# A change to a kernel

A Trainium2 kernel in raw Bass. Each change is traced through the code before it is run; then its result is given, and at the end why.

## The inputs

From the reference program:

~~~python
D_MODEL = 1024
BATCH = 1
SEQ = 1024
DEPTH = 1
DEC_BATCH = 8
DEC_SEQ = 1
PAST_LEN = 8192
PAGE_SIZE = 128
N_META = 16
RET_HEADS = 4
RET_HEAD_DIM = 128
RET_W = RET_HEADS * RET_HEAD_DIM
CONV_CH = D_MODEL - RET_W
CONV_WIDTH = 31
CHUNK = 128
ROPE_BASE = 10000.0
D_FF = ((8 * D_MODEL // 3 + 255) // 256) * 256
IN_COLS = 4 * RET_W + 2 * CONV_CH
EPS = 1e-6
kernel_name = "hymba_retnet_conformer_decode_step"
_drawn_inputs = setup_inputs
def setup_inputs(seed: int = 0) -> dict:
    key = jax.random.key(seed)
    ks = jax.random.split(key, 20)
    f32 = jnp.float32
    nrm = lambda k, shape, s: jax.random.normal(k, shape, f32) * s
    gain = lambda k: 1.0 + nrm(k, (DEPTH, D_MODEL), 0.05)
    return {
        "x_prompt": nrm(ks[0], (BATCH, SEQ, D_MODEL), 1.0),
        "x_sample": nrm(ks[1], (DEC_BATCH, DEC_SEQ, D_MODEL), 1.0),
        "state_ret": nrm(ks[2], (DEPTH, DEC_BATCH, RET_HEADS, RET_HEAD_DIM, RET_HEAD_DIM), 0.1),
        "state_conv": nrm(ks[3], (DEPTH, DEC_BATCH, CONV_WIDTH - 1, CONV_CH), 0.5),
        "meta_tokens": nrm(ks[4], (N_META, D_MODEL), 1.0),
        "norm_mix_pre": gain(ks[5]),
        "norm_mix_post": gain(ks[6]),
        "norm_ffn_pre": gain(ks[7]),
        "norm_ffn_post": gain(ks[8]),
        "w_in": nrm(ks[9], (DEPTH, D_MODEL, IN_COLS), D_MODEL ** -0.5),
        "conv_w": nrm(ks[10], (DEPTH, CONV_WIDTH, CONV_CH), CONV_WIDTH ** -0.5),
        "conv_b": nrm(ks[11], (DEPTH, CONV_CH), 0.02),
        "conv_ln_g": 1.0 + nrm(ks[12], (DEPTH, CONV_CH), 0.05),
        "conv_ln_b": nrm(ks[13], (DEPTH, CONV_CH), 0.02),
        "w_out": nrm(ks[14], (DEPTH, RET_W + CONV_CH, D_MODEL), (RET_W + CONV_CH) ** -0.5),
        "w_ffn_in": nrm(ks[15], (DEPTH, D_MODEL, 2 * D_FF), D_MODEL ** -0.5),
        "w_ffn_out": nrm(ks[16], (DEPTH, D_FF, D_MODEL), D_FF ** -0.5),
    }
def setup_inputs(seed=0):
    import zlib
    import numpy as np
    out = dict(_drawn_inputs(seed))
    spreads = {}
    factors = {'conv_ln_b': 4.899}
    for name, (base, spread) in spreads.items():
        noise = np.random.default_rng([zlib.crc32(name.encode()), seed]).standard_normal(out[name].shape)
        drawn = base * np.exp(spread * noise) if base else spread * noise
        out[name] = __import__('jax').numpy.asarray(drawn.astype(out[name].dtype))
    for name, factor in factors.items():
        out[name] = (out[name] * factor).astype(out[name].dtype)
    return out
~~~

## The kernel

This version passes the check below. Parts that the changes do not touch are left out, as marked.

~~~python
from contextlib import ExitStack
import concourse.bass as bass
from concourse import mybir
ALU = mybir.AluOpType
ACT = mybir.ActivationFunctionType
AX_X = mybir.AxisListType.X
F32 = mybir.dt.float32
F32R = mybir.dt.float32r
P = 128
D = 1024
SEQ = 1024
META = 16
NS = 8
# ... lines 14 to 18 left out
CW = 31
# ... lines 20 to 25 left out
T_OUT = SEQ + NS
TILES = SEQ // P
# ... lines 28 to 36 left out
SLOTS = 4
FRAW = 3
HALF = T_OUT // 2
# ... lines 40 to 54 left out
N_IN = 24
N_OUT = 8
TAPS = (CT - 1) * CW
OUT_TILES = [(i * P, P) for i in range(TILES)] + [(SEQ, NS)]
MIX_PRODUCTS = {8: (-7, -6, -5), 9: (-4, -3), 10: (-2, -1)}
OPERAND = (0, 4, 2, 3, 5, 1, 6)
LAST_ORDER = (5, 7, 3, 4, 6, 1, 8, 0, 2)
# ... lines 62 to 73 left out
def build(nc, x_prompt, x_sample, state_ret, state_conv, meta, n_mix_pre, n_mix_post, n_ffn_pre,
          n_ffn_post, w_in, conv_w, conv_b, ln_g, ln_b, w_out, w_ffn_in, w_ffn_out,
          tab, tab_mask, tab_rope,
          y_prompt, y_sample, ret_prompt, conv_prompt, ret_sample, conv_sample):
    ctx = ExitStack()
    with ctx:
        def at(name, shape, off, dt=F32):
            return nc.alloc_sbuf_tensor_at(name, shape, dt, offset=off)
        def sem(name):
            return ctx.enter_context(nc.semaphore(name))
        A = (nc.sbuf_base + 31) // 32 * 32
        half_in, half_out = KT * T_IN * 4, KT * T_OUT * 4
        B = A + 2 * half_in
        C = B + 2 * half_in
        CTAIL = C + SLOTS * 4096 + SLOTS * 8192
# ... lines 89 to 97 left out
        x1_f = [at("x1_f0", [P, 28, P], x1_at[1][0]),
                at("x1_f1", [P, 28, P], B + 4 * tile_b + 2 * T_OUT * 4 - 12 * P * 4)]
# ... lines 100 to 110 left out
        o_last = at("o_last", [P, 9, D], A)
# ... lines 112 to 123 left out
        w_keep = [at(f"w_keep{i}", [P, 2, D // 2], B + 4 * tile_b + SLOTS * T_OUT * 4 + i * 4096, F32R)
                  for i in range(KEEP)]
        ffn_acc = at("ffn_acc", [P, KT, T_OUT], B + 4 * tile_b)
# ... lines 127 to 129 left out
        act_lo = at("act_lo", [P, 4, HALF], B + 2 * T_OUT * 4, F32R)
        x0_at = B + 4 * tile_b + KT * T_OUT * 4
# ... lines 132 to 157 left out
        h_fin = [at(f"h_fin{t}", [P, D], CTAIL + 4096 * t if t < 5 else x0_at + 4096 * (t - 5)) for t in range(9)]
# ... lines 159 to 193 left out
        s_tab, s_tab2, s_x, s_misc, s_gpre = sem("tables_in"), sem("rotation_and_mask_in"), [sem(f"x_in{t}") for t in range(9)], sem("misc_in"), sem("gain_pre_then_gain_last_in")
        s_nh = sem("neg_half_set_then_u_pad_zeroed_then_gain_diagonal_built")
        s_ss, s_var, s_rstd, s_xs, s_xT, s_xhi, s_xlo = (sem(n) for n in (
            "x_then_ffn_sumsq", "x_then_ffn_var", "x_then_ffn_rstd", "x_scaled", "x_transposed_then_ffn_gained", "xn_hi_done", "xn_lo_done"))
        s_cwT, s_cw, s_scT, s_sp = (sem(n) for n in (
            "convw_transposed", "convw_copied", "sconv_transposed", "sample_conv_products"))
        raw_in = [sem(f"raw_in{r}") for r in range(SLOTS)]
        s_whi, s_wlo = sem("w_hi_done"), sem("w_lo_done")
        s_job = sem("in_job_done")
        s_ab, s_t1, s_vg = sem("ab_evacuated"), sem("qk_times_cos"), sem("vg_evacuated")
        s_glu, s_sw, s_rot = sem("glu_done"), sem("qk_swapped"), sem("qk_rotated")
        s_sws = sem("swapped_times_sin")
        s_kTt = sem("k_transposed")
        s_tap, s_ptap, s_pprod = sem("conv_tap_done"), sem("tile0_tap_summed"), sem("tile0_tap_product")
        s_ysd = sem("sample_conv_done")
        s_smT, s_smc, s_vs, s_vm, s_km = (sem(n) for n in (
            "small_rows_transposed", "conv_rows_copied", "v_sample_done", "v_meta_done", "k_meta_done"))
        s_vTt, s_S, s_vtok, s_ktok, s_st, s_O, s_kv, s_R, s_sq, s_red, s_ovar, s_orstd, s_on, s_oT, s_ret, s_rhi, s_rlo = (
            sem(n) for n in ("v_transposed", "scores_done", "v_tok_done", "k_tok_done", "scores_masked", "o_done",
                             "kv_done", "R_done", "o_squared", "o_sumsq", "o_var", "o_rstd", "o_normed",
                             "oT_done", "ret_out", "ret_hi", "ret_lo"))
        s_kcol, s_sgam, s_vbd = (sem(n) for n in (
            "k_sample_scaled", "state_decayed", "state_updated"))
        s_vout, s_vb = sem("v_sample_out"), [sem(f"v_sample_rows{r}") for r in range(2)]
        s_rp, s_cpout, s_csout = sem("ret_prompt_out"), sem("conv_prompt_out"), sem("conv_sample_out")
        s_yT, s_bn, s_lvar, s_lrstd, s_nm, s_yn, s_ynT, s_cs, s_chi, s_clo = (sem(n) for n in (
            "y_transposed", "bn_stats_and_aggr", "ln_var", "ln_rstd", "ln_shift", "y_normed",
            "yn_transposed", "conv_out", "conv_hi", "conv_lo"))
        s_state = [sem(f"state_in_then_out{i}") for i in range(H)]
        s_os, s_qsp, s_ossq, s_osvar, s_osr, s_osn, s_osb, s_osg, s_oshi, s_oslo = (
            sem(n) for n in ("os_done", "sample_q_spread", "os_sumsq", "os_var", "os_rstd", "os_normed", "os_back", "os_gated",
                             "os_hi", "os_lo"))
        s_wojob, s_wo = sem("out_job_done"), sem("out_evacuated")
        s_gains = sem("gains_in")
        s_h_in = [sem(f"h_in{r}") for r in range(3)]
        s_mT, s_mss, s_mvar, s_mr, s_mg, s_h, s_hss, s_hvar, s_hr, s_hs, s_hT, s_fhi, s_flo = (sem(n) for n in (
            "mix_transposed", "mix_sumsq", "mix_var", "mix_rstd", "mix_scaled", "h_done", "h_sumsq", "h_var",
            "h_rstd", "h_scaled", "h_transposed", "xf_hi_done", "xf_lo_done"))
        s_xa, s_xs32, s_xs14, s_shi, s_slo = (sem(n) for n in (
            "x_first_half_copied", "x_sums_3_2", "x_sums_1_4", "x_sums_hi", "x_sums_lo"))
        s_spill = [sem(f"h_spilled{r}") for r in range(3)]
        s_ysmp = sem("ffn_samples_copied")
        s_tail = sem("h_back_in")
        fraw_in = [sem(f"ffn_raw_in{r}") for r in range(FRAW)]
        s_T, s_ohi, s_olo, s_asum, s_plo = (sem(n) for n in (
            "ffn_w_sums", "ffn_w_hi", "ffn_w_lo", "ffn_act_sums", "ffn_w_lo_pool"))
        s_pd, s_s1, s_s2, s_s3, s_c21, s_sgb, s_c22, s_p2, s_sga, s_c12, s_p1 = (sem(n) for n in (
# ... lines 241 to 252 stand in the diff
            return TILE_ORDER.index(t)
        def pairs_before(t):
            return 0 if t < 2 else 1 if t == TILES else t // 2 + 1
        def mix_pair(t):
            return MIX_PAIR[t]
        def mix_group(i):
            return mix[0][:, :, :, 2 * P:2 * P + NS] if i == SAMPLES else mix[i][:, :, :, 0:2 * P]
        def mix_sources(i):
            return slice(META + MIX_TILES[i][0] * P, META + MIX_TILES[i][1] * P)
        def mixT(r):
            return qT[:, r // 2, META + r % 2 * (2 * P):META + (r % 2 + 1) * (2 * P)]
        def tok_jobs(t):
            return N_OUT + t - 1
        def subs_of(first, k):
            return (0, 1) if not first or k >= 7 else (0,) if k < 0 else (1,)
        def products(g, k, s, first):
            return k + 8 if first and k < 7 else 28 * g + 2 * k + s + 1
        def splits(g, k):
            return k + 8 if k < 0 else 18 * g + 1 + k
        def hi_splits(g, k):
            return k + 8 if k < 0 else 21 * g + 1 + k
        def w_ops_at(k, first, last):
            if first:
                return (k + AHEAD,) if k >= 7 else ()
            return (k + AHEAD,) if k + AHEAD < (14 if last else 20) else ()
        def lo_ready(eng, g, k, first=False):
            if k == 20:
                eng.wait_ge(s_plo, 3 * g + 1)
            elif k in (0, 1) and not first:
                eng.wait_ge(s_plo, 3 * g - 1 + k)
            else:
                eng.wait_ge(s_olo, splits(g, k))
        def part_of(k):
            if k < 0:
                return 0, k + 7
            e, p = divmod(k, 7)
            return e, DOWN_P[p] if e == 2 else p
        def raw_pair(e):
            return ((0, 1), (2, 0), (1, 2))[e]
        def tile_order(j):
            return (0, 2, 3, 1) if j == 6 else (0, 1, 2, 3)
# ... lines 294 to 296 left out
        def side(first):
            return ffn_acc[:, 0, HALF:T_OUT] if first else x_side
        def gate_1(first):
            return ffn_acc[:, 1, HALF:T_OUT] if first else e_sg[:, :]
        def sub_cols(s):
            return slice(s * SUBW[0], s * SUBW[0] + SUBW[s])
# ... lines 303 to 330 left out
        def x_block(t):
            if t < 4:
                c = slice(t // 2 * P, t // 2 * P + P)
                return x0_hi[:, :, c], x0_lo[:, :, c], x0_sum[:, :, c]
            if t < TILES:
# ... lines 336 to 338 left out
        def x_rows(t, src, first=True):
            if t < TILES:
# ... lines 341 to 365 left out
        def conv_cols(k):
            return slice(META + (k - 1) * P, META + k * P)
# ... lines 368 to 378 left out
        def _(sp):
# ... lines 380 to 389 left out
            def load_unit(r, cols, done):
                sp.wait_ge(s_wlo, done)
                sp.dma_start(raw[:, r, :].rearrange("p (k n) -> p k n", k=KT), cols).then_inc(raw_in[r], 16)
# ... lines 393 to 433 left out
                sp.wait_ge(s_job, 3 * N_IN - SLOTS + r + 1)
                sp.dma_start(wo_raw[:, r, :].rearrange("p (k n) -> p k n", k=KT),
                             w_out_v[:, :, r * P:(r + 1) * P]).then_inc(raw_in[r], 16)
            sp.wait_ge(s_vbd, NS)
            for i in range(H):
                sp.dma_start(ret_sample[0, :, i].rearrange("b d e -> d b e"), state_sb[:, i]).then_inc(s_state[i], 16)
            sp.wait_ge(s_state[3], 32)
            sp.wait_ge(s_os, SLOTS)
            load_unit(3, w_out_v[:, :, 3 * P:4 * P], N_IN + SLOTS)
            for r in range(3):
                sp.wait_ge(s_state[r], 32)
                sp.wait_ge(s_whi, N_IN + r + 1)
                load_unit(r, w_out_v[:, :, (SLOTS + r) * P:(SLOTS + r + 1) * P], N_IN)
            sp.wait_ge(s_R, TILES + 1)
            sp.dma_start(ret_prompt[0, 0].rearrange("h d e -> d h e"), R[:, TILES % 2]).then_inc(s_rp, 16)
            load_unit(3, w_out_v[:, :, 7 * P:8 * P], N_IN + 2 * SLOTS)
            sp.wait_ge(s_clo, len(CONV_ORDER))
            sp.wait_ge(s_rlo, len(MIX_TILES))
            sp.wait_ge(s_oslo, 1)
            sp.wait_ge(s_rp, 16)
            sp.dma_start(gain_mp[:, :], n_mix_post[0:1, :].to_broadcast([P, D])).then_inc(s_gains, 16)
            sp.dma_start(gain_fp[:, :], n_ffn_pre[0:1, :].to_broadcast([P, D])).then_inc(s_gains, 16)
            def load_h(o):
                t = TILE_ORDER[o]
                c0, n = OUT_TILES[t]
                src = x_prompt[0, c0:c0 + n, :] if t < TILES else x_sample[:, 0, :]
                sp.dma_start(h[o % 3][0:n, :], src).then_inc(s_h_in[o % 3], 16)
            def load_gate_up(slot, g, e, up):
                sp.dma_start(f_raw[:, slot, :].rearrange("p (k n) -> p k n", k=KT),
                             w_gu_v[:, :, bass.ds(g * (2 * P) + (e * P + up * DFF), P)]).then_inc(fraw_in[slot], 16)
            def load_down(slot, g, e):
                sp.dma_start(f_raw[:, slot, :],
                             w_ffn_out[0, bass.ds(g * (2 * P) + e * P, P), :]).then_inc(fraw_in[slot], 16)
            def load_down_half(slot, g, mh):
                sp.dma_start(f_raw[:, slot, :].rearrange("p (e n) -> p e n", e=2),
                             w_ffn_out[0, bass.ds(g * (2 * P), 2 * P), mh * (D // 2):(mh + 1) * (D // 2)].rearrange(
                                 "(e p) n -> p e n", p=P)).then_inc(fraw_in[slot], 16)
            sp.wait_ge(s_mT, 2)
            for o in range(3):
                load_h(o)
            load_gate_up(0, 0, 0, 0)
            load_gate_up(1, 0, 0, 1)
# ... lines 476 to 482 stand in the diff
                    load_h(o + 2)
            def ffn_loads(g, first=False, last=False):
                if not first:
                    sp.wait_ge(s_olo, splits(g - 1, 13))
                    load_gate_up(0, g, 0, 0)
                    sp.wait_ge(s_olo, splits(g - 1, 19))
                    load_gate_up(2, g, 1, 0)
                    sp.wait_ge(s_plo, 3 * g - 2)
                    load_gate_up(1, g, 0, 1)
                    sp.wait_ge(s_olo, splits(g, 5))
                    load_gate_up(0, g, 1, 1)
                    sp.wait_ge(s_olo, splits(g, 6))
                    if last:
                        load_down(1, g, 0)
                    else:
                        load_down_half(1, g, 0)
                else:
                    sp.wait_ge(s_olo, splits(0, 6))
                    load_gate_up(2, 0, 1, 0)
                    load_gate_up(0, 0, 1, 1)
                    load_down_half(1, 0, 0)
                sp.wait_ge(s_olo, splits(g, 12))
                if last:
                    load_down(2, g, 1)
                else:
                    load_down_half(2, g, 1)
            ffn_loads(0, first=True)
            with sp.Fori(1, NG - 1) as g:
                ffn_loads(g)
            ffn_loads(NG - 1, last=True)
            sp.wait_ge(s_pd, 28 * NG)
# ... lines 514 to 538 stand in the diff
            sp.wait_ge(s_cpout, 16)
            sp.wait_ge(s_csout, 32)
        @block.gpsimd
        def _(pool):
            g = nc.gpsimd
            def power(dst, src, wait, count, done):
                pool.wait_ge(wait, count)
                g.tensor_tensor(dst, src, nhalf[0:src.shape[0], 0:src.shape[1]], ALU.pow).then_inc(done, 1)
            g.memset(nhalf[:, :], -0.5).then_inc(s_nh, 1)
            g.memset(u[:, :, 0:UPAD], 0.0).then_inc(s_nh, 1)
            pool.wait_ge(s_nh, 1)
            for t in range(9):
                n = rows_of(t)
                power(st[0:n, 20 + t:21 + t], st[0:n, 10 + t:11 + t], s_var, t + 1, s_rstd)
                if t == 3:
                    pool.wait_ge(s_whi, 1)
                    g.tensor_tensor(w_lo[:, 0, :], raw[:, 0, :], w_hi[:, 0, :].bitcast(F32),
                                    ALU.subtract).then_inc(s_wlo, 1)
            def pool_tap(k):
                pool.wait_ge(s_pprod, k + 1)
                if k >= 2:
                    pool.wait_ge(s_ptap, k - 1)
                dst = u[:, 0, META:META + SEQ] if k == CW - 1 else cacc[:, 1, :]
                g.tensor_tensor(dst, cacc[:, 1, :], tapp[:, k % 2, :], ALU.add).then_inc(s_ptap, 1)
            for k in range(1, 18):
                pool_tap(k)
            pool.wait_ge(s_tab2, 2 * 16)
            for j in range(24):
                un, c = divmod(j, 3)
                c0, n = unit_chunks(8 + un)[c]
                dst = (qT if un < H else kT)[:, un % H, c0:c0 + n]
                sw = swp[:, j % 2, 0:n]
                pool.wait_ge(s_sw, 2 * (j + 1))
                g.tensor_tensor(sw, sw, rope[:, 1, c0:c0 + n], ALU.mult).then_inc(s_sws, 1)
                pool.wait_ge(s_sws, j + 1)
                pool.wait_ge(s_t1, CREDIT_AB + j + 1)
                g.tensor_tensor(dst, rc[:, j % 2, 0:n], sw, ALU.add).then_inc(s_rot, 1)
                if j % 2:
                    pool_tap(18 + j // 2)
            pool_tap(CW - 1)
            def ln_power(k):
                m = conv_rows(k)
                q = 80 + 3 * (k % 2)
# ... lines 582 to 599 left out
            for n in range(TILES):
# ... lines 601 to 609 left out
            def mix_power(o):
                n = OUT_TILES[TILE_ORDER[o]][1]
                power(st[0:n, 114 + o:115 + o], st[0:n, 105 + o:106 + o], s_mvar, o + 1, s_mr)
            def h_power(o):
                n = OUT_TILES[TILE_ORDER[o]][1]
                power(st[0:n, 141 + o:142 + o], st[0:n, 132 + o:133 + o], s_hvar, o + 1, s_hr)
            def x_sum_1(t):
                _, _, xs = x_block(t)
                pool.wait_ge(s_xs32, 2 * pairs_before(t) + 2)
                g.tensor_tensor(xs[:, 20:24], xs[:, 16:20], x_a[:, 0:4, 0:4 if t == TILES else P],
                                ALU.add).then_inc(s_xs14, 1)
            def x_sum_4(t):
                _, _, xs = x_block(t)
                pool.wait_ge(s_xs32, 2 * pairs_before(t) + 2)
                g.tensor_tensor(xs[:, 24:28], x_a[:, 4:8, 0:4 if t == TILES else P], xs[:, 16:20],
# ... lines 625 to 630 left out
            def first_sum(i):
# ... lines 632 to 636 left out
                elif i == 1:
                    pool.wait_ge(fraw_in[0], 16)
                    pool.wait_ge(s_T, 1)
                    g.tensor_tensor(t2, t3, gate[:, 0:half], ALU.add).then_inc(s_T, 1)
# ... lines 641 to 645 left out
            def w_sums(gg, e):
# ... lines 647 to 658 left out
                g.tensor_tensor(t2, t3, gate[:, 0:half], ALU.add).then_inc(s_T, 1)
# ... lines 660 to 685 left out
            def act_sum_5(gg, first):
                pool.wait_ge(s_p2, 4 * gg + 4)
                g.tensor_tensor(side(first), side(first), e_s3[:, :], ALU.add).then_inc(s_asum, 1)
# ... lines 689 to 697 left out
            def h_add(o):
                n = OUT_TILES[TILE_ORDER[o]][1]
                pool.wait_ge(s_mg, o + 1)
                pool.wait_ge(s_h_in[o % 3], 16 * (o // 3 + 1))
                g.tensor_tensor(h[o % 3][0:n, :], h[o % 3][0:n, :], m_sc[0:n, :], ALU.add).then_inc(s_h, 1)
# ... lines 703 to 730 left out
            x_sum_4(3)
            h_add(6)
            h_power(6)
            mix_power(7)
            x_sum_1(5)
            x_sum_4(5)
            h_add(7)
            h_power(7)
            mix_power(8)
            h_add(8)
            h_power(8)
            x_sum_1(7)
            x_sum_4(7)
            def ffn_group(gg, first=False):
                w_sums(gg, 1)
                act_lo_of(gg, 1, 0, e_s2[:, :])
                act_sum_3(gg, first)
                pool.wait_ge(s_asum, 4 * gg + 1)
                act_lo_of(gg, 2, 1, x_diff)
                w_sums(gg, 2)
                act_sum_4(gg)
                act_lo_of(gg, 3, 3, e_s3[:, :])
                pool.wait_ge(s_asum, 4 * gg + 2)
                act_lo_of(gg, 4, 2, x_diff)
                act_sum_5(gg, first)
                act_1(gg, first)
                act_sum_6(gg)
                w_op_lo(gg, 20)
                pool.wait_ge(s_asum, 4 * gg + 4)
                act_lo_of(gg, 5, 0, side(first))
                act_lo_of(gg, 6, 2, x_diff)
                w_sums(gg + 1, 0)
            ffn_group(0, first=True)
            with pool.Fori(1, NG - 1) as i:
                ffn_group(i)
            w_sums(NG - 1, 1)
            act_lo_of(NG - 1, 1, 1, e_s3[:, :])
            act_lo_of(NG - 1, 2, 0, e_s2[:, :])
            act_lo_of(NG - 1, 3, 3, e_s3[:, :])
            act_lo_of(NG - 1, 4, 2, e_s2[:, :])
            def out_power(o):
                n, q = OUT_TILES[LAST_ORDER[o]][1], 96 + 3 * o
# ... lines 773 to 782 stand in the diff
            out_power(0)
            for o in range(5):
# ... lines 785 to 793 stand in the diff
            act.dma_start(x_st[0:META, 0, :], meta[:, :]).then_inc(s_x[0], 16)
            act.dma_start(x_st[META:META + NS, 0, :], x_sample[:, 0, :]).then_inc(s_x[0], 16)
            act.sem_inc(s_ab, CREDIT_AB)
            act.sem_inc(s_vg, CREDIT_AB)
            act.sem_inc(s_wo, CREDIT_AB)
            def x_square(t):
                n = rows_of(t)
                act.wait_ge(s_x[t], 32 if t == 0 else 16)
                if t >= 1:
                    act.wait_ge(s_ss, t)
                s.activation(junk0[0:n, :], x_st[0:n, t, :], ACT.Square,
                             accum_out=st[0:n, t:t + 1]).then_inc(s_ss, 1)
            def x_hi(t):
                act.wait_ge(s_xT, t + 1)
                src = ps2[:, x_pair(t), :].rearrange("p (k n) -> p k n", k=KT)
                if t == 0:
                    s.copy(xn_hi[:, :, 0:META], src[:, :, 0:META])
                    s.copy(xn_hi[:, :, META + SEQ:T_IN], src[:, :, META:META + NS]).then_inc(s_xhi, 1)
                else:
                    c0 = META + (t - 1) * P
                    s.copy(xn_hi[:, :, c0:c0 + P], src).then_inc(s_xhi, 1)
            def w_split_hi(n):
                src = wo_raw if N_IN <= n < N_IN + 3 else raw
                dst = w2_hi if n >= N_IN + SLOTS else w_hi
                act.wait_ge(raw_in[n % SLOTS], 16 * (n // SLOTS + 1))
                m = n - SLOTS
                if 0 <= m < N_IN - SLOTS:
                    act.wait_ge(s_job, len(FIRST_JOBS) if m < 2 else 3 * (m + 1))
                if N_IN - SLOTS <= m < N_IN:
                    act.wait_ge(s_job, 3 * N_IN - SLOTS + m - (N_IN - SLOTS) + 1)
                elif m >= N_IN:
                    act.wait_ge(s_kv, TILES + 1)
                s.copy(dst[:, n % SLOTS, :], src[:, n % SLOTS, :]).then_inc(s_whi, 1)
            x_square(0)
            x_square(1)
            x_square(2)
            x_hi(0)
            x_square(3)
            x_hi(1)
            w_split_hi(0)
            x_hi(2)
            x_square(4)
# ... lines 836 to 855 left out
            for un in range(N_IN - SLOTS):
                if un != 1:
                    w_split_hi(un + LEADS)
                kind, r = divmod(un, 4)
                if un < 8:
                    kind, r = un % 2, un // 2
                for uu, c in unit_parts(un):
# ... lines 863 to 865 left out
                    if un == 0:
                        kind = uu
                    act.wait_ge(s_job, j + 1)
                    src = ps[:, in_bank(uu, c), 0:n]
                    if kind == 0:
                        s.copy(u[:, r, UPAD + c0:UPAD + c0 + n], src).then_inc(s_ab, 1)
                    elif kind == 1:
# ... lines 873 to 875 left out
                    elif kind <= 3:
# ... lines 877 to 950 left out
            def y_silu(k):
                m = conv_rows(k)
                act.wait_ge(s_ynT, k + 1)
                for ct in range(CT):
                    dst = u[:, ct, conv_cols(k)] if k else ys[:, ct, :]
                    s.activation(dst, ps[:, 7, ct * P:ct * P + m], ACT.Silu,
# ... lines 957 to 960 left out
            for n in range(TILES):
                if n == 6:
                    os_square()
                if n + 1 < TILES:
# ... lines 965 to 1018 left out
            def square(dst, src, n, acc, done):
                s.activation(dst, src.rearrange("p (k n) -> p k n", k=8), ACT.Square, scale=D ** -0.5,
                             accum_out=acc).then_inc(done, 1)
            def mean(dst, src, done):
                s.activation(dst, src, ACT.Identity, bias=t_sm[0:dst.shape[0], C_EPS:C_EPS + 1]).then_inc(done, 1)
            def mix_sum(o):
                t = TILE_ORDER[o]
                n = OUT_TILES[t][1]
# ... lines 1027 to 1034 left out
            def h_sum(o):
                n = OUT_TILES[TILE_ORDER[o]][1]
# ... lines 1037 to 1043 left out
            def x_rows_of(t):
                return ps2[:, 3, :].rearrange("p (k n) -> p k n", k=KT)[:, :, 0:4 if t == TILES else P]
            def x_first(t):
# ... lines 1047 to 1051 left out
                s.copy(x_a[:, :, 0:4 if t == TILES else P], x_rows_of(t)).then_inc(s_xa, 1)
# ... lines 1053 to 1111 left out
            def product_step(g, k, first, last=False):
# ... lines 1113 to 1115 left out
                if p == 0:
                    if e == 1:
                        if first:
                            for r in range(3):
                                act.wait_ge(s_spill[r], 48)
# ... lines 1121 to 1227 left out
            for o, t in enumerate(LAST_ORDER):
                n = OUT_TILES[t][1]
                act.wait_ge(s_fT, o + 1)
# ... lines 1231 to 1235 left out
        def _(dve):
# ... lines 1237 to 1239 left out
            def x_var(t):
                n = rows_of(t)
                dve.wait_ge(s_ss, t + 1)
                v.tensor_scalar(st[0:n, 10 + t:11 + t], st[0:n, t:t + 1], 1.0 / D, EPS,
                                ALU.mult, ALU.add).then_inc(s_var, 1)
# ... lines 1245 to 1270 left out
            def conv_tap(k):
# ... lines 1272 to 1275 left out
                if w == CW - 1:
                    dve.wait_ge(s_glu, 3 * (ct + 1))
                    v.tensor_scalar(tap_acc, win, cw[:, ct, w:w + 1], cw[:, ct, CW:CW + 1],
                                    ALU.mult, ALU.add).then_inc(s_tap, 1)
                else:
                    v.scalar_tensor_tensor(out=win if w == 0 else tap_acc, in0=win,
                                           scalar=cw[:, ct, w:w + 1], in1=tap_acc,
                                           op0=ALU.mult, op1=ALU.add).then_inc(s_tap, 1)
# ... lines 1284 to 1309 left out
            def sample_taps():
# ... lines 1311 to 1319 left out
                v.tensor_reduce(ysc[:, :, :], sprod[:, :, :, :], AX_X, ALU.add).then_inc(s_sp, 1)
                dve.wait_ge(s_sp, 9)
                v.tensor_tensor(ysc[:, :, :], ysc[:, :, :],
                                cw[:, :, CW:CW + 1].to_broadcast([P, CT, NS]), ALU.add).then_inc(s_sp, 1)
            tap = 0
            for un in range(N_IN - SLOTS):
# ... lines 1326 to 1328 left out
                kind, r = divmod(un, 4)
                if un < 8:
                    kind, r = un % 2, un // 2
                for c, (c0, n) in enumerate(unit_chunks(un)):
                    j = job_of(un, c)
                    jg = 3 * r + c
                    if kind == 1:
# ... lines 1336 to 1340 left out
                    elif kind in (2, 3):
# ... lines 1342 to 1349 left out
                    if un == 7 and c == 2:
                        dve.wait_ge(s_glu, 12)
                        dve.wait_ge(s_sp, 10)
                        for ct in range(CT):
                            v.scalar_tensor_tensor(out=ys[:, ct, :], in0=u[:, ct, UPAD + META + SEQ:UCOLS],
                                                   scalar=cw[:, ct, CW - 1:CW], in1=ysc[:, ct, :],
                                                   op0=ALU.mult, op1=ALU.add).then_inc(s_ysd, 1)
# ... lines 1357 to 1370 left out
            def state_update(b):
# ... lines 1372 to 1374 left out
                for hh in range(H):
                    sv = state_sb[:, hh, b, :]
                    ins = v.scalar_tensor_tensor(out=sv, in0=v_rows[:, b % 2, hh * DH:(hh + 1) * DH],
                                                 scalar=kcol[:, hh, b:b + 1], in1=sv, op0=ALU.mult, op1=ALU.add)
# ... lines 1379 to 1404 left out
            def os_var():
                dve.wait_ge(s_ossq, 1)
                v.tensor_scalar(st[0:H * NS, 60:61], st[0:H * NS, 59:60], 1.0 / DH, EPS,
                                ALU.mult, ALU.add).then_inc(s_osvar, 1)
# ... lines 1409 to 1417 left out
            def ln_stats(k):
# ... lines 1419 to 1427 left out
                v.tensor_scalar(st[0:m, q:q + 1], st[0:m, 79:80], 1.0, EPS, ALU.mult, ALU.add).then_inc(s_lvar, 1)
# ... lines 1429 to 1441 left out
            for n in range(TILES):
                if n + 1 < TILES:
# ... lines 1444 to 1454 left out
                v.tensor_reduce(st[:, 24:28], sqj[:, :, :], AX_X, ALU.add).then_inc(s_red, 1)
                dve.wait_ge(s_red, n + 1)
                v.scalar_tensor_tensor(out=st[:, 28:32], in0=st[:, 24:28], scalar=1.0 / DH,
                                       in1=t_sm[:, C_EPS:C_EPS + H], op0=ALU.mult, op1=ALU.add).then_inc(s_ovar, 1)
# ... lines 1459 to 1462 left out
                for hh in range(H):
                    ins = v.scalar_tensor_tensor(out=R[:, (n + 1) % 2, hh, :], in0=R[:, n % 2, hh, :],
                                                 scalar=gam[hh] ** P, in1=ps[:, 4, hh * DH:(hh + 1) * DH],
                                                 op0=ALU.mult, op1=ALU.add)
# ... lines 1467 to 1487 left out
            ret_out(TILES - 1)
# ... lines 1489 to 1491 left out
            def mix_scale(o):
                t = TILE_ORDER[o]
                n = OUT_TILES[t][1]
# ... lines 1495 to 1502 left out
            def h_scale(o):
                n = OUT_TILES[TILE_ORDER[o]][1]
# ... lines 1505 to 1512 left out
            def x_even_lo(t):
                xh, xl, _ = x_block(t)
                n = 4 if t == TILES else P
                dve.wait_ge(s_fhi, 2 * pairs_before(t) + (2 if t == TILES else 1))
# ... lines 1517 to 1519 left out
            def x_sum_3(t):
                _, _, xs = x_block(t)
                dve.wait_ge(s_xa, pairs_before(t) + 1)
                if t == TILES:
                    dve.wait_ge(s_fhi, 2 * pairs_before(t) + 2)
                dve.wait_ge(s_hT, place(t) + 1)
                v.tensor_tensor(xs[:, 12:16], x_a[:, 0:4, 0:4 if t == TILES else P],
# ... lines 1527 to 1538 left out
            def x_sums_lo(t, i):
                xh, xl, xs = x_block(t)
                q = slice(20, 28) if i else slice(12, 20)
# ... lines 1542 to 1549 left out
            def u2(g, e, first, k, last):
                for ss in subs_of(first, k):
# ... lines 1552 to 1560 left out
                    v.tensor_tensor(e_s2[:, c], ps[:, 4 + 2 * ss, 0:SUBW[ss]], e_s1[:, c], ALU.add).then_inc(s_s2, 1)
            def u3(g, e, first, k):
                for ss in subs_of(first, k):
                    c = sub_cols(ss)
                    dve.wait_ge(s_pd, products(g, k, ss, first))
                    v.tensor_tensor(e_s3[:, c], ps[:, 4 + 2 * ss, 0:SUBW[ss]], e_s1[:, c], ALU.add).then_inc(s_s3, 1)
            def gate2(g, e, first, k):
                for ss in subs_of(first, k):
                    c = sub_cols(ss)
                    dve.wait_ge(s_s3, 4 * g + 2 * e + ss + 1)
                    v.tensor_tensor(e_s1[:, c], ps[:, 5 + 2 * ss, 0:SUBW[ss]], e_s3[:, c], ALU.add).then_inc(s_c21, 1)
            def up2(g, e, first, k):
                for ss in subs_of(first, k):
# ... lines 1574 to 1577 left out
                    v.tensor_tensor(e_s3[:, c], ps[:, 1 + 2 * ss, 0:SUBW[ss]], e_s3[:, c], ALU.add).then_inc(s_c22, 1)
            def act2(g, e, first, k, last):
                dst = e_s3 if e or last else side(first)
                for ss in subs_of(first, k):
# ... lines 1582 to 1585 left out
                    v.tensor_tensor(dst[:, c], e_s3[:, c], e_s1[:, c], ALU.mult).then_inc(s_p2, 1)
            def up1(g, e, first, k):
                for ss in subs_of(first, k):
                    c = sub_cols(ss)
                    dve.wait_ge(s_pd, products(g, k, ss, first))
                    v.tensor_tensor(e_s2[:, c], ps[:, 1 + 2 * ss, 0:SUBW[ss]], e_s2[:, c], ALU.add).then_inc(s_c12, 1)
# ... lines 1592 to 1665 left out
            x_even_lo(6)
            w_op_lo(0, -2, True)
            w_op_lo(0, -1, True)
            u3(0, 0, True, -4)
            gate2(0, 0, True, -4)
            h_scale(8)
            up2(0, 0, True, -3)
            x_sums_lo(5, 1)
            x_sum_3(7)
            x_sum_2(7)
            x_odd_lo(7)
            x_sums_lo(7, 0)
            up1(0, 0, True, -1)
            act1(0, 0, True, -1)
            u2(0, 0, True, 1, False)
            x_sums_lo(7, 1)
            u3(0, 0, True, 3)
            gate2(0, 0, True, 3)
            up2(0, 0, True, 4)
            w_op_lo(0, 7, True)
            w_op_lo(0, 8, True)
            up1(0, 0, True, 6)
            act1(0, 0, True, 6)
            act2(0, 0, True, -3, False)
            w_op_lo(0, 9, True)
            w_op_lo(0, 10, True)
            w_op_lo(0, 11, True)
            w_op_lo(0, 12, True)
            act2(0, 0, True, 4, False)
            def out_var(o):
                n, q = OUT_TILES[LAST_ORDER[o]][1], 96 + 3 * o
                dve.wait_ge(s_ss, 9 + o + 1)
                v.tensor_scalar(st[0:n, q + 1:q + 2], st[0:n, q:q + 1], 1.0 / D, EPS,
                                ALU.mult, ALU.add).then_inc(s_var, 1)
            def out_scale(o):
                t = LAST_ORDER[o]
                n, q = OUT_TILES[t][1], 96 + 3 * o
                dve.wait_ge(s_gpre, 32)
                dve.wait_ge(s_rstd, 9 + o + 1)
                v.scalar_tensor_tensor(out=o_last[0:n, t, :], in0=ps2[0:n, Y_PAIRS[o], :],
                                       scalar=st[0:n, q + 2:q + 3],
                                       in1=g_last[0:n, :], op0=ALU.mult, op1=ALU.mult).then_inc(s_fsc, 1)
# ... lines 1708 to 1714 stand in the diff
                                       scalar=st[0:n, q + 2:q + 3], in1=h_fin[t][0:n, cols],
                                       op0=ALU.mult, op1=ALU.add).then_inc(s_yd, 1)
            def ffn_group(g, first=False):
                for k in range(7 if first else 0, 14):
                    product_step(g, k, first)
                up1(g, 1, first, 13)
                for j in range(7):
                    mh, nh = DOWN_QUADRANT[DOWN_P[j]]
                    for pos, i in enumerate(tile_order(j)):
                        dve.wait_ge(s_down, 28 * g + 4 * j + pos + 1)
                        a = ffn_acc[:, 4 * mh + i, nh * HALF:(nh + 1) * HALF].rearrange("p (a n) -> p a n", a=2)
                        if first and j < 4:
                            if j == 3 and i == 0:
                                dve.wait_ge(s_alo, 5)
                            v.tensor_copy(a, tile_banks(i)).then_inc(s_acc, 1)
                        else:
                            v.tensor_tensor(a, tile_banks(i), a, ALU.add).then_inc(s_acc, 1)
                for k in range(2, AHEAD):
                    w_op_lo(g + 1, k)
            def last_group(g):
                for k in range(14):
                    product_step(g, k, False, True)
                up1(g, 1, False, 13)
                act1(g, 1, False, 13)
                for j in range(24):
                    c, m = DOWN_ORDER[j // KT], j % KT
                    c0, n = DOWN_CHUNKS[c]
                    dve.wait_ge(s_down, ACC_LAST + j + 1)
                    a = ffn_acc[:, m, c0:c0 + n]
                    v.tensor_tensor(a, ps[:, 4 + j % 4, 0:n], a, ALU.add).then_inc(s_acc, 1)
                    if j == 2 * KT:
                        dve.wait_ge(s_acc, ACC_LAST + j)
                        for a in range(2):
                            ins = v.tensor_copy(y_smp[:, :, 4 * a:4 * a + 4],
                                                ffn_acc[:, :, a * HALF + 2 * P:a * HALF + 2 * P + 4])
                        ins.then_inc(s_ysmp, 1)
                    if j - 1 in Y_STEPS:
                        out_var(Y_STEPS.index(j - 1))
                    if j - 2 in Y_STEPS:
                        out_scale(Y_STEPS.index(j - 2))
            ffn_group(0, first=True)
            with dve.Fori(1, NG - 1) as i:
                ffn_group(i)
            last_group(NG - 1)
            out_var(6)
            out_var(7)
            out_scale(6)
            out_var(8)
# ... lines 1763 to 1771 stand in the diff
            tr = pe.transpose
            pe.wait_ge(s_tab, 16)
            def x_tile(t):
                n = rows_of(t)
                pe.wait_ge(s_xs, t + 1)
                if t == 2 or t >= 4:
                    pe.wait_ge(s_xlo, {2: 1, 4: 3, 5: 2}.get(t, t - 1))
                for k in range(KT):
                    ins = tr(ps2[:, x_pair(t), k * P:k * P + n], xs_st[0:n, t % 3, k * P:(k + 1) * P], ident[0:n, 0:n])
                ins.then_inc(s_xT, 1)
            def unit(r, c, c0, n, mhi, mlo):
                out = ps[:, in_bank(r, c), 0:n]
                for k in range(KT):
                    ins = three_pass(out, w_hi[:, r, k * P:(k + 1) * P], w_lo[:, r, k * P:(k + 1) * P],
                                     mhi[:, k, c0:c0 + n], mlo[:, k, c0:c0 + n], k == 0, k == KT - 1)
                return ins
            def project(g0, g1, before, credit, chunks, mhi, mlo, done, credit0=0):
                with pe.Fori(g0, g1) as g:
                    for r in range(SLOTS):
                        pe.wait_ge(s_wlo, SLOTS * g + SLOTS + r + 1)
                        for c, (c0, n) in enumerate(chunks):
                            if r < 2 and before is not None:
                                pe.wait_ge(before[0], before[1] + 3 * r + c + 1)
                            pe.wait_ge(credit, 3 * (SLOTS * (g - g0) + r) + c + 1 + credit0)
                            unit(r, c, c0, n, mhi, mlo).then_inc(done, 1)
            def first_job(un, c, tiles=9, k0=0, k1=KT):
                pe.wait_ge(s_wlo, SLOTS + un + 1)
                pe.wait_ge(s_xlo, tiles)
                if un >= 2:
                    pe.wait_ge(s_ab, CREDIT_AB + job_of(un - 2, c) + 1)
                c0, n = IN_CHUNKS[c]
                for k in range(k0, k1):
                    ins = three_pass(ps[:, in_bank(un, c), 0:n], w_hi[:, un, k * P:(k + 1) * P],
                                     w_lo[:, un, k * P:(k + 1) * P], xn_hi[:, k, c0:c0 + n], xn_lo[:, k, c0:c0 + n],
                                     k == 0, k == KT - 1)
                if k1 == KT:
                    ins.then_inc(s_job, 1)
            def keep_busy(n):
                for _ in range(n):
                    tr(ps[:, 1, 0:P], ident, ident)
            for t, n in enumerate((24, 2, 6, 8)):
                keep_busy(n)
# ... lines 1814 to 1870 left out
            def load_chunk(n):
                c = slice(META + n * P, META + (n + 1) * P)
# ... lines 1873 to 1896 left out
            def o_back(n):
                c = slice(META + n * P, META + (n + 1) * P)
                pe.wait_ge(s_on, n + 1)
                pe.wait_ge(s_ktok, min(n + 3, TILES))
# ... lines 1901 to 1933 left out
            def out_job(r):
# ... lines 1935 to 1942 left out
                elif r == 2:
                    pe.wait_ge(s_vtok, TILES)
                elif r == 4:
                    pe.wait_ge(s_st, TILES)
# ... lines 1947 to 1949 left out
                for k in range(KT):
                    kc = slice(k * P, (k + 1) * P)
# ... lines 1952 to 1964 left out
            for n in range(TILES):
                c = slice(META + n * P, META + (n + 1) * P)
                if n + 1 < TILES:
# ... lines 1968 to 2002 left out
            y_back(TILES)
            out_job(4)
            o_back(TILES - 1)
# ... lines 2006 to 2008 left out
            def out_tok(t, second):
# ... lines 2010 to 2012 left out
                if second:
                    if t == 2:
                        pe.wait_ge(s_cs, CT * (TILES + 1))
# ... lines 2016 to 2022 left out
                for k in range(KT):
                    kc = slice(k * P, (k + 1) * P)
# ... lines 2025 to 2027 left out
            def mix_back(t):
                pair = mix_pair(t)
                if t == 0:
                    pe.wait_ge(s_wo, CREDIT_AB + N_OUT - 1)
                    pe.wait_ge(s_R, TILES + 1)
                    pe.wait_ge(s_oslo, 1)
                elif t == 1:
                    pe.wait_ge(s_ret, TILES)
                for r in range(N_OUT):
                    if t == 0 and r == N_OUT - 1:
                        pe.wait_ge(s_wo, CREDIT_AB + N_OUT)
                    src = smix[:, r, :] if t == TILES else mixT(r)[:, t * P:(t + 1) * P]
                    ins = tr(ps2[0:OUT_TILES[t][1], pair, r * P:(r + 1) * P], src, ident)
                ins.then_inc(s_mT, 1)
            def h_back(t):
                n = OUT_TILES[t][1]
# ... lines 2044 to 2054 left out
            def product(g, k, first):
# ... lines 2056 to 2058 left out
                for ss in subs_of(first, k):
# ... lines 2060 to 2089 left out
                    for kk in range(4):
                        q = 4 * OPERAND[p] + kk
                        kc = slice(kk * P, (kk + 1) * P)
# ... lines 2093 to 2135 left out
            def out_tile(o):
                t = LAST_ORDER[o]
                n = OUT_TILES[t][1]
                pe.wait_ge(s_acc, ACC_LAST + (8 if o < 3 else 16 if o < 7 else 24))
                if o >= 2:
                    used = [q for q in range(o) if Y_PAIRS[q] == Y_PAIRS[o]]
                    if used:
                        pe.wait_ge(s_fsc, used[-1] + 1)
                if t == TILES:
                    pe.wait_ge(s_ysmp, 1)
                for k in range(KT):
                    if t < TILES:
# ... lines 2148 to 2151 left out
                ins.then_inc(s_fT, 1)
            def down_product(g, j):
# ... lines 2154 to 2158 left out
                for i in tile_order(j):
# ... lines 2160 to 2164 left out
                    kc = slice(i * P, (i + 1) * P)
                    for n in range(2):
                        c = slice(n * QUAD, (n + 1) * QUAD)
# ... lines 2168 to 2204 left out
            def gain_tile(o, k0=0, k1=KT):
                t = LAST_ORDER[o]
                n = OUT_TILES[t][1]
# ... lines 2208 to 2244 left out
def kernel(**inputs):
# ... lines 2246 to 2254 left out
    for name, a in arrays.items():
        args.append(nc.dram_tensor(name, a.shape, F32, kind="ExternalInput").ap())
    for i, shape in enumerate(_OUTS):
        args.append(nc.dram_tensor(f"out_{i}", shape, F32, kind="ExternalOutput").ap())
# ... lines 2259 to 2261 left out
~~~

## The check

Each version is built for the chip and then run in the instruction-level simulator with its race detector on. The run must end, and the outputs must be finite and agree with the reference within bounds. A version can fail by a data race, a semaphore race, a deadlock, NaN or inf, wrong values, a read of memory that it has not written, or a refusal by the build. The simulator fills memory that was never written with NaN and refuses most reads of bytes that still belong to an earlier tile.

## Change 1, to the kernel above

~~~diff
--- before.py
+++ after.py
@@ -241,12 +241,13 @@
             "ffn_products_done", "p1_copied", "u2_done", "u3_done", "gate2_done", "gate2_silu", "up2_done",
             "act2_done", "gate1_silu", "up1_done", "act1_done"))
         s_ahi, s_alo, s_down, s_acc = (sem(n) for n in ("act_hi_done", "act_lo_done", "down_done", "acc_added"))
-        s_fT, s_fsc, s_y = (sem(n) for n in (
-            "ffn_transposed", "ffn_scaled", "y_done"))
-        s_yd, s_yout = sem("y_done_vector"), sem("y_out")
+        s_fT, s_fsc = sem("ffn_transposed"), sem("ffn_scaled")
+        s_yd, s_yout = sem("y_done"), sem("y_out")
         block = ctx.enter_context(nc.Block())
-        h_scr = nc.dram_tensor("h_scratch", [T_OUT, D], F32, kind="Internal").ap()
         v_scr = nc.dram_tensor("v_scratch", [NS, RW], F32, kind="Internal").ap()
+        def y_rows(t, cols=slice(0, D)):
+            c0, n = OUT_TILES[t]
+            return y_prompt[0, c0:c0 + n, cols] if t < TILES else y_sample[:, 0, cols]
         def half_of(t):
             return (t % 2) * HALF + t // 2 * P + (4 if t // 2 >= 2 else 0)
         def place(t):
@@ -476,7 +477,7 @@
             for o, t in enumerate(TILE_ORDER):
                 c0, n = OUT_TILES[t]
                 sp.wait_ge(s_h, o + 1)
-                sp.dma_start(h_scr[c0:c0 + n, :], h[o % 3][0:n, :]).then_inc(s_spill[o % 3], 16)
+                sp.dma_start(y_rows(t), h[o % 3][0:n, :]).then_inc(s_spill[o % 3], 16)
                 if 1 <= o and o + 2 < 9:
                     sp.wait_ge(s_hs, o)
                     sp.wait_ge(s_spill[(o - 1) % 3], 16 * ((o - 1) // 3 + 1))
@@ -514,25 +515,14 @@
             for r in range(3):
                 sp.wait_ge(s_spill[r], 3 * 16)
             sp.dma_start(g_last[:, :], n_ffn_post[0:1, :].to_broadcast([P, D])).then_inc(s_gpre, 16)
-            for t in LAST_ORDER:
-                c0, n = OUT_TILES[t]
-                sp.dma_start(h_fin[t][0:n, :], h_scr[c0:c0 + n, :]).then_inc(s_tail, 16)
-            def store(t, cols):
-                c0, n = OUT_TILES[t]
-                dst = y_prompt[0, c0:c0 + n, cols] if t < TILES else y_sample[:, 0, cols]
-                sp.dma_start(dst, o_last[0:n, t, cols]).then_inc(s_yout, 16)
-            for o in range(5):
-                sp.wait_ge(s_y, o + 1)
-                store(LAST_ORDER[o], slice(0, D))
+            for t in LAST_ORDER[7:]:
+                sp.dma_start(h_fin[t][:, :], y_rows(t)).then_inc(s_tail, 16)
             sp.wait_ge(s_yd, 1)
-            store(LAST_ORDER[7], slice(0, D))
+            sp.dma_start(y_rows(LAST_ORDER[7]), o_last[:, LAST_ORDER[7], :]).then_inc(s_yout, 16)
             for i in range(2):
+                cols = slice(i * 512, (i + 1) * 512)
                 sp.wait_ge(s_yd, 2 + i)
-                store(LAST_ORDER[8], slice(i * 512, (i + 1) * 512))
-            sp.wait_ge(s_y, 6)
-            store(LAST_ORDER[5], slice(0, D))
-            sp.wait_ge(s_yd, 4)
-            store(LAST_ORDER[6], slice(0, D))
+                sp.dma_start(y_rows(LAST_ORDER[8], cols), o_last[:, LAST_ORDER[8], cols]).then_inc(s_yout, 16)
             sp.wait_ge(s_yout, 10 * 16)
             for i in range(H):
                 sp.wait_ge(s_state[i], 32)
@@ -773,10 +763,10 @@
                 power(st[0:n, q + 2:q + 3], st[0:n, q + 1:q + 2], s_var, 9 + o + 1, s_rstd)
             def out_add(o):
                 t = LAST_ORDER[o]
-                n = OUT_TILES[t][1]
-                pool.wait_ge(s_tail, 9 * 16)
                 pool.wait_ge(s_fsc, o + 1)
-                g.tensor_tensor(o_last[0:n, t, :], o_last[0:n, t, :], h_fin[t][0:n, :], ALU.add).then_inc(s_y, 1)
+                pool.dma_start(y_rows(t), o_last[0:OUT_TILES[t][1], t, :], accum_op=ALU.add).then_inc(s_yout, 16)
+            for r in range(3):
+                pool.wait_ge(s_spill[r], 48)
             pool.wait_ge(s_gpre, 32)
             g.tensor_tensor(g_diag[:, :, :], g_last[:, :].rearrange("p (k n) -> p k n", k=KT),
                             ident.unsqueeze(1).to_broadcast([P, KT, P]), ALU.mult).then_inc(s_nh, 1)
@@ -785,9 +775,10 @@
                 out_power(o + 1)
                 out_add(o)
             out_power(6)
+            out_add(5)
             out_power(7)
+            out_add(6)
             out_power(8)
-            out_add(5)
         @block.scalar
         def _(act):
             s = nc.scalar
@@ -1708,7 +1699,7 @@
             def out_finish(o, cols, count):
                 t = LAST_ORDER[o]
                 n, q = OUT_TILES[t][1], 96 + 3 * o
-                dve.wait_ge(s_tail, 9 * 16)
+                dve.wait_ge(s_tail, 2 * 16)
                 dve.wait_ge(s_rstd, 9 + o + 1)
                 dve.wait_ge(s_xT, 9 + count)
                 v.scalar_tensor_tensor(out=o_last[0:n, t, cols], in0=ps2[0:n, GAIN_PAIRS[o], cols],
@@ -1763,9 +1754,6 @@
             out_finish(7, slice(0, D), 1)
             out_finish(8, slice(0, 512), 2)
             out_finish(8, slice(512, D), 2)
-            t = LAST_ORDER[6]
-            dve.wait_ge(s_fsc, 7)
-            v.tensor_tensor(o_last[0:NS, t, :], o_last[0:NS, t, :], h_fin[t][0:NS, :], ALU.add).then_inc(s_yd, 1)
         @block.tensor
         def _(pe):
             mm = nc.tensor.matmul
~~~

### Trace

1. Hunks in order.
- a. `s_y` is removed; `s_yd` stays, under a new name string.
- b. `h_scr` is removed; `y_rows(t, cols)` is added, a view of `y_prompt` rows c0:c0+n or of `y_sample[:, 0]`.
- c. The SP spill of `h[o % 3]` goes to `y_rows(t)`, still on `s_spill[o % 3]`.
- d. SP tail: `h_fin` is reloaded for `LAST_ORDER[7:]` only (`s_tail`); SP stores three pieces on `s_yd` and `s_yout`; the final wait stays `10 * 16`.
- e. Pool `out_add` becomes an accumulating DMA from `o_last` into `y_rows(t)` on `s_yout`; the `s_tail` wait goes, waits on `s_spill[r]` are added.
- f. Pool order becomes power 6, add 5, power 7, add 6, power 8.
- g. DVE `out_finish` waits `s_tail >= 32`.
- h. The DVE add for the sample tile and its `s_yd` increment are removed.

2. Shapes (b, c, d). `LAST_ORDER = (5, 7, 3, 4, 6, 1, 8, 0, 2)`, so `[7:]` is tiles 0 and 2, both with n = 128. `h_fin[t][:, :]` is [128, 1024] and matches `y_rows(t)`. Tile 8 gives `y_sample[:, 0, 0:1024]`, [8, 1024], against `h[..][0:8, :]` and `o_last[0:8, 8, :]`. The form is the one the old `store` used, and the shapes agree.

3. Spill before reload (c, d). Nine spills over three semaphores give 48 each. The loop `sp.wait_ge(s_spill[r], 3 * 16)` stands above the reloads, so y rows 0:128 and 256:384 hold h when read. `s_tail` takes two increments, 32 in total, and DVE waits for the full 32.

4. Reload against overwrite (d). Can the store of tile 0 overwrite y rows while the reload still reads them? The store waits `s_yd >= 1`, raised by `out_finish(7, ...)`, which first waits `s_tail >= 32`. Tile 2's halves wait for `s_yd` 2 and 3, later instructions of the same DVE sequence that repeat the `s_tail` wait. Both stores are therefore behind both reloads. `s_yd` now ends at 3, the highest value waited for.

5. Values (e, h). For o = 0..6 (tiles 5, 7, 3, 4, 6, 1, 8) `out_scale` writes `o_last[0:n, t, :]` as scaled FFN output; the DMA adds it to h already in y. The sum equals the old `o_last + h_fin`. Tiles 0 and 2 add `h_fin` in `out_finish` and are stored plainly. All nine tiles are covered once, and tile 8 is not added twice since hunk h removes its DVE add.

6. Accumulate ordering (e). The Trainium skill, "DMA: Bandwidth & Descriptors", states that accumulation is available only from GpSimd and that an accumulating DMA must wait for an earlier DMA on the same bytes. The queue is `pool`, and `pool.wait_ge(s_spill[r], 48)` precedes the first `out_add`. The seven destinations are disjoint row ranges, also disjoint from tiles 0 and 2. The source is guarded by `pool.wait_ge(s_fsc, o + 1)`. In the printed code nothing rewrites `o_last[:, t]` for those tiles afterwards.

7. Waits lost with `s_tail` (e, h). Pool no longer reads `h_fin`. The old wait also carried SP's knowledge (`s_pd >= 28 * NG`, spills); `s_gpre >= 32` comes from the `g_last` DMA issued after the same SP waits, and Pool still waits on it. The removed DVE wait `s_fsc >= 7` guarded only the removed add; `out_add(6)` now holds that wait.

8. Deadlock in the new Pool order (f). Pool: power 6 needs `s_var >= 16`; `out_add(5)` needs `s_fsc >= 6`; power 7 needs `s_var >= 17`; `out_add(6)` needs `s_fsc >= 7`; power 8 needs `s_var >= 18`. DVE after `last_group`: `out_var(6)`, `out_var(7)`, `out_scale(6)`, `out_var(8)`, then the finishes. The explicit calls begin at 6, so `out_scale(0..5)` fall inside `last_group`; `Y_STEPS` itself is left out. `out_scale(5)` needs `s_rstd >= 15`, power 5, issued in the loop at o = 4. `out_scale(6)` needs `s_rstd >= 16`, power 6, which precedes add 5. `out_add(6)` then passes, and power 8 follows `out_var(8)`. `out_finish(7)` needs 17 and `out_finish(8)` 18, both reachable. PE's `gain_tile` waits are left out. No printed cycle.

9. Count on `s_yout`. Pool: 7 × 16 = 112. SP: 3 × 16 = 48. Total 160, equal to `10 * 16`, the only wait, and only the full count meets it. No partial value is waited on, so different increments cannot meet the wait early.

10. Who increments `s_yout`, and from what value. Before the change all ten increments came from SP. Now the semaphore is shared between software-generated DMAs on GpSimd and hardware-generated DMAs on SP. The same DMA page of the Trainium skill gives the rule that a DMA semaphore is dedicated and must be 0 at first DMA use. Pool's first use is `out_add(0)`. SP's first store waits `s_yd >= 1`, behind `out_finish(7)`, behind `s_rstd >= 17`, which is power 7. Pool issues power 7 after `out_add(0..5)`. So Pool's first DMA is issued with `s_yout` at 0, and the first-use condition holds. SP's first increment then comes on a semaphore already holding between 0 and 96 or more, and `out_add(6)` may be in flight with SP's stores. On sharing one semaphore between these two kinds of queue, beyond the word dedicated, the Trainium skill does not say; its stated hazard is a wait on a partial count, which step 9 excludes. The passing code already has later DMAs on non-zero semaphores (`s_state`, `s_gpre`), but none printed mixes Pool with SP, so a residual risk of refusal remains here.

11. Neighbours on Pool. The DMAs sit between `power` instructions on `st`, and touch no `st` column. Descriptor volume: each DMA is 128 rows of 4096 bytes, 1024 elements per row, under the 2048-element limit of the inline add; seven of them with contiguous rows are not a complex pattern. A 2-port DVE instruction could delay descriptor writing but releases the port at its end.

12. SBUF aliasing. Fewer `h_fin` tiles are written, which only removes accesses. `o_last` at A is read by DMA after the same `s_fsc` counts that earlier preceded the Pool add and the store, and no space grows.

13. Weighing. Shapes, values, counts and orders close on printed lines. The riskiest new access is the accumulating DMA onto y rows that the spill wrote; `pool.wait_ge(s_spill[r], 48)` closes it, and the reload against the plain store is closed by `dve.wait_ge(s_tail, 2 * 16)`. The sharing of `s_yout` across Pool and SP is the one open point, possible rather than certain. The version is expected to pass.

Verdict before the run: it passes the check (chance of passing: 66 in 100).

### Result

The version failed with a semaphore race.

~~~text
SemaphoreRace: SP (I-430) increments semaphore 254:y_out from 112 to 128 and is not ordered after Pool (I-9012)'s wait for it >= 112, which can be met by Pool (I-1098) (incremented it to 64), Pool (I-1102) (incremented it to 80), Pool (I-1106) (incremented it to 96), Pool (I-1110) (incremented it to 112) and also by Pool (I-1102) (incremented it to 80), Pool (I-1106) (incremented it to 96), Pool (I-1110) (incremented it to 112) and this update: on hardware the wait may pass after either.
~~~

## Trying a fix

The message names a wait by Pool (I-9012) for `y_out` >= 112. No printed line has it; likely the build adds it to await Pool's own DMAs, for 7 accumulating DMAs times 16 is 112. Pool's increments end at 112 (I-1110), and SP (I-430) takes the same semaphore to 128. SP's three stores wait only for `s_yd`, so they are ordered neither after that wait nor after all seven Pool increments, and an SP increment could replace a Pool one. The change set this off by putting `out_add` on `s_yout`. Step 10 suspected the sharing, but step 9 counted only the wait for 160. Pool's DMAs need a semaphore of their own; ordering SP's stores behind them would add needless dependencies. SP must then wait for 112 and 48 separately.

~~~diff
--- before.py
+++ after.py
@@ -243,5 +243,5 @@
         s_ahi, s_alo, s_down, s_acc = (sem(n) for n in ("act_hi_done", "act_lo_done", "down_done", "acc_added"))
         s_fT, s_fsc = sem("ffn_transposed"), sem("ffn_scaled")
-        s_yd, s_yout = sem("y_done"), sem("y_out")
+        s_yd, s_yout, s_yadd = sem("y_done"), sem("y_out"), sem("y_added")
         block = ctx.enter_context(nc.Block())
         v_scr = nc.dram_tensor("v_scratch", [NS, RW], F32, kind="Internal").ap()
@@ -524,5 +524,6 @@
                 sp.wait_ge(s_yd, 2 + i)
                 sp.dma_start(y_rows(LAST_ORDER[8], cols), o_last[:, LAST_ORDER[8], cols]).then_inc(s_yout, 16)
-            sp.wait_ge(s_yout, 10 * 16)
+            sp.wait_ge(s_yout, 3 * 16)
+            sp.wait_ge(s_yadd, 7 * 16)
             for i in range(H):
                 sp.wait_ge(s_state[i], 32)
@@ -765,5 +766,5 @@
                 t = LAST_ORDER[o]
                 pool.wait_ge(s_fsc, o + 1)
-                pool.dma_start(y_rows(t), o_last[0:OUT_TILES[t][1], t, :], accum_op=ALU.add).then_inc(s_yout, 16)
+                pool.dma_start(y_rows(t), o_last[0:OUT_TILES[t][1], t, :], accum_op=ALU.add).then_inc(s_yadd, 16)
             for r in range(3):
                 pool.wait_ge(s_spill[r], 48)
~~~

Only Pool increments `s_yadd`, to 112, and only SP increments `s_yout`, to 48, so each full count can be met only by its own DMAs. SP still awaits all ten output transfers. The extra semaphore takes the place of the removed `s_y`, so the total returns to that of the passing version. The remaining risk is a fault hidden behind this one, such as an ordering of the accumulating DMAs, which the spill waits appear to cover. Chance of passing: 88 in 100.

The patched version passed the check.

The run confirms that separate totals close the race; it was not run on a chip. The patch cures the fault: neither queue's increments can meet the other's count. It adds no order between SP's stores and Pool's adds, and gives up no part of the change. That the build adds the Pool wait remains a guess, since the pass does not show who wrote it. No other printed semaphore mixes the two queues.

## Why change 1 failed

The rule that decides, settled from the tools' source: an increment that a wait for at least a count did not count, and that could replace a counted one, is safe only when it is ordered after the wait, or after the increments that the wait counted. The Trainium skill, "DMA: Bandwidth & Descriptors", agrees that DMAs sharing a semaphore can fill a count early. Before the change only SP incremented `s_yout`. Harm on a chip is unsettled: SP's wait for `10 * 16` still covered all ten writes, and what the Pool wait guards is not printed.

The trace in hindsight. Step 9 went wrong: "the only wait, and only the full count meets it. No partial value is waited on". It took the written waits for all the waits. The Pool wait is not printed, so its absence from the trace carries no blame.

Step 10 found the right place. It noted that `out_add(6)` "may be in flight with SP's stores", cited the rule of a dedicated semaphore, and saw that no printed semaphore mixes Pool with SP. It then leaned on step 9 to exclude the hazard and called the remainder a risk "of refusal" rather than a semaphore race. `then_inc(s_yout, 16)` on both queues, with no order between their completions, was reason to name a semaphore race as the risk here. Step 13 repeats the error of step 9 where it says that counts "close on printed lines".

Step 11 says "each DMA is 128 rows", which is false for `out_add(6)`: it moves tile 8, which has 8 rows. Nothing in the failure rests on this. The deciding steps for the data, 3, 4 and 6, hold, and the patched version shows no second fault.

To carry over. When a change adds GpSimd-issued DMAs, check whether their completion semaphore is also incremented from another queue. If it is, test each wait on it, and also Pool's own total (16 times its DMA count), which a wait may use here even though no printed line names it. An increment from the other queue that the wait does not count, and that could replace a counted one, races if it is ordered neither after that wait nor after the increments that the wait counts.
